# A change to a kernel

A Trainium2 kernel in Tile. Each change is traced through the code before it is run; then its result is given, and at the end why.

## The inputs

From the reference program:

~~~python
D_MODEL = 1024
BATCH = 1
SEQ = 512
DEPTH = 1
CHUNK = 64
N_HEADS_A = 4
HEAD_DIM_A = 64
WIDTH_A = N_HEADS_A * 2 * HEAD_DIM_A
Q_BLOCK = 128
N_HEADS_B = 8
HEAD_DIM_B = 64
WIDTH_B = N_HEADS_B * HEAD_DIM_B
N_PREV_CHUNKS = 8
REL_CLIP = 128
IN_COLS = 3 * WIDTH_A + 3 * WIDTH_B + 2 * D_MODEL
N_EXPERTS = 32
TOP_K = 4
D_FF = 1024
SWIGLU_ALPHA = 1.702
SWIGLU_LIMIT = 7.0
EXPERT_BLOCK = 128
DEEPNORM_ALPHA = (2 * DEPTH) ** 0.25
DEEPNORM_BETA = (8 * DEPTH) ** -0.25
LN_EPS = 1e-5
HEAD_DIM = D_MODEL // 16
NSA_HEADS = 6
NSA_KV_GROUPS = 2
NSA_HPG = NSA_HEADS // NSA_KV_GROUPS
CMP_BLOCK = 32
CMP_STRIDE = 16
CMP_HIDDEN = 2 * HEAD_DIM
SLC_BLOCK = 64
SLC_TOPN = 16
WINDOW = 512
NSA_QBLOCK = 64
FORCE_BONUS = 1000.0
NEG_BIG = -1e30
LB_FLOOR = 1e-30
SB_HEADS = 4
SB_QBLOCK = 128
HG_HEADS = 6
HG_KDIM = HEAD_DIM
HG_VDIM = HEAD_DIM
HG_CHUNK = 64
NUM_BUCKETS = 32
MAX_DISTANCE = 128
D_NSA = NSA_HEADS * HEAD_DIM
D_KV = NSA_KV_GROUPS * HEAD_DIM
D_SB = SB_HEADS * HEAD_DIM
def setup_inputs(seed=0):
    out = dict(first_inputs(seed))
    for name, value in second_inputs(seed + 1).items():
        if name != "x":
            out[name + "_2"] = value
    return out
def setup_inputs(seed=0):
    import zlib
    import numpy as np
    out = dict(_drawn_inputs(seed))
    spreads = {}
    factors = {'b_gate': 8.0,
     'lambda_q1': 24.477,
     'lambda_k1': 3.869,
     'lambda_q2': 4.906,
     'lambda_k2': 6.718,
     'subln_w': 5.452,
     'rel_bias': 8.0,
     'w_branch_b': 3.459,
     'b_router': 8.0,
     'b_exp_in': 8.0,
     'b_exp_out': 8.0,
     'cmp_pos_2': 8.0,
     'w_ck1_2': 5.547,
     'w_ck2_2': 5.529,
     'hg_norm_w_2': 5.943,
     'rel_bias_2': 5.089,
     'ln_b_2': 2.667}
    for name, (base, spread) in spreads.items():
        noise = np.random.default_rng([zlib.crc32(name.encode()), seed]).standard_normal(out[name].shape)
        drawn = base * np.exp(spread * noise) if base else spread * noise
        out[name] = jnp.asarray(drawn.astype(out[name].dtype))
    for name, factor in factors.items():
        out[name] = (out[name] * factor).astype(out[name].dtype)
    return out
~~~

## The kernel

This version passes the check below. Parts that the changes do not touch are left out, as marked.

~~~python
from contextlib import ExitStack
import numpy as np
import concourse.bacc as bacc
import concourse.bass as bass
import concourse.mybir as mybir
import concourse.tile as tile
from concourse._compat import with_exitstack
from concourse.bass_utils import run_bass_kernel_spmd
F32 = mybir.dt.float32
FR = mybir.dt.float32r
BF = mybir.dt.bfloat16
I32 = mybir.dt.int32
U32 = mybir.dt.uint32
AF = mybir.ActivationFunctionType
OP = mybir.AluOpType
AX = mybir.AxisListType
NEG = -1.0e30
ALPHA = 2.0 ** 0.25
NS, NH = 17, 10
LL = 4, 2
CE = 20
LP = 1
HF, SF = 104, 85
GX = 12
OL, OS, OL2, OS2, OE = 1, 1, 3, 1, 26
PK = (0, 2)
GMAX = 7.0 * (1.0 + float(np.tanh(7.0 * 0.851)))
def f(ap):
    return ap.bitcast(F32)
def mix_in(main, fill, nm, nf):
    i = j = 0
    for _ in main:
        i += 1
        while j * nm < i * nf:
            j += 1
            if next(fill, 1):
                break
    for _ in fill:
        pass
class K:
    def __init__(self, tc, ctx, a, out, dbg):
        self.tc, self.nc, self.a, self.out, self.dbg = tc, tc.nc, a, out, dbg
        E = ctx.enter_context
        self.const = E(tc.tile_pool(name="const", bufs=1))
        self.S = E(tc.tile_pool(name="S", bufs=NS))
        self.W = E(tc.tile_pool(name="W", bufs=2))
        self.P = E(tc.tile_pool(name="P", bufs=2, space=bass.MemoryType.PSUM))
        self.D = E(tc.tile_pool(name="D", bufs=1, space=bass.MemoryType.DRAM))
        self.n = 0
        self.ws_init()
    def uid(self, s):
        self.n += 1
        return f"{s}_{self.n}"
    def slot(self, shape, dt=FR, name="s"):
        small = int(np.prod(shape[1:])) <= 1024
        return self.S.tile(shape, dt, name=self.uid(name), tag="H" if small else "S", bufs=NH if small else NS)
    def ps(self, shape, tag, bufs):
        return self.P.tile(shape, F32, name=self.uid(tag), tag=tag, bufs=bufs)
    def mm(self, shape=(128, 512)):
        return self.ps(list(shape), "mm", 4)
    def tp(self, shape=(128, 4, 128)):
        return self.ps(list(shape), "tp", 2)
    def sc(self, shape=(128, 512)):
        return self.ps(list(shape), "sc", 2)
    def w(self, shape, dt, tag, bufs=2):
        return self.W.tile(shape, dt, name=self.uid(tag), tag=tag, bufs=bufs)
    def mm3(self, out, l, r, start, stop, **kw):
        (lh, ll), (rh, rl) = l, r
        mm = self.nc.tensor.matmul
        mm(out, lh, rh, start=start, stop=False, **kw)
        mm(out, lh, rl, start=False, stop=False, **kw)
        mm(out, ll, rh, start=False, stop=stop, **kw)
    def mm3s(self, ops, start, stop):
        for x, y in ((0, 0), (0, 1), (1, 0)):
            for out, l, r in ops:
                self.nc.tensor.matmul(out, l[x], r[y], start=start and x == y, stop=stop and x == 1)
    def split(self, src, hi, lo, scale=1.0):
        nc = self.nc
        nc.scalar.activation(hi, src, AF.Copy, scale=scale)
        if scale == 1.0:
            nc.vector.tensor_tensor(lo, src, f(hi), op=OP.subtract)
        else:
            nc.vector.scalar_tensor_tensor(lo, src, scale, f(hi), op0=OP.mult, op1=OP.subtract)
    def ws_init(self):
        self.plan, self.raws, self.ready = [], [], []
        self.ws_ld = self.ws_sp = self.ws_used = 0
        self.look_l, self.look_s = 2, 1
        self.ws_cap = 1 << 30
    def ws_add(self, shape, *pieces):
        self.plan.append((shape, pieces))
    def ws_cols(self, w, c0, n):
        w3 = w.rearrange("(k p) c -> p k c", p=128)[:, :, c0:c0 + n]
        self.ws_add([128, w3.shape[1], n], (lambda r: r, w3))
    def ws_pump(self, nl, ns):
        nl = min(nl, self.ws_cap, len(self.plan))
        while self.ws_ld < nl:
            shape, pieces = self.plan[self.ws_ld]
            raw = self.slot(shape, F32, "raw")
            for sel, src in pieces:
                self.nc.sync.dma_start(sel(raw), src)
            self.raws.append(raw)
            self.ws_ld += 1
        while self.ws_sp < min(ns, self.ws_ld):
            shape, _ = self.plan[self.ws_sp]
            raw = self.raws[self.ws_sp]
            hi = self.slot(shape, FR, "whi")
            lo = self.slot(shape, FR, "wlo")
            self.split(raw, hi, lo)
            self.raws[self.ws_sp] = None
            self.ready.append((hi, lo))
            self.ws_sp += 1
    def ws_get(self):
        i = self.ws_used
        self.ws_used += 1
        self.ws_pump(i + 1 + self.look_s + self.look_l, i + 1 + self.look_s)
        r = self.ready[i]
        self.ready[i] = None
        return r
    def gb(self, g, b):
        t = self.slot([128, 2, 1024], F32, "gb")
        for i, n in enumerate((g, b)):
            ap = self.a[n]
            self.nc.sync.dma_start(t[:, i, :], bass.AP(tensor=ap.tensor, offset=ap.offset, ap=[[0, 128], [1, 1024]]))
        return t[:, 0, :], t[:, 1, :]
    def consts(self):
        nc, c = self.nc, self.const
        t = self.w([128, 512], I32, "s")
        nc.gpsimd.iota(t[:, :128], pattern=[[1, 128]], base=0, channel_multiplier=-1)
        self.ident = c.tile([128, 128], F32, name="ident")
        nc.vector.tensor_scalar(self.ident, t[:, :128], 0.0, None, op0=OP.is_equal)
        self.ones = c.tile([128, 128], F32, name="ones")
        nc.vector.memset(self.ones, 1.0)
        self.eps = c.tile([128, 1], F32, name="eps")
        nc.vector.memset(self.eps, 1e-5)
        self.mhalf = c.tile([128, 8], F32, name="mhalf")
        nc.vector.memset(self.mhalf, -0.5)
    def dists(self):
        nc = self.nc
        self.dist = self.slot([128, 512], F32, "dist")
        t2 = self.w([128, 512], I32, "s")
        nc.gpsimd.iota(t2, pattern=[[1, 512]], base=-384, channel_multiplier=-1)
        nc.scalar.activation(self.dist, t2, AF.Abs)
# ... lines 143 to 158 left out
    def transp(self, src, i, hi, lo):
        nc = self.nc
        for g in range(2):
            tp = self.tp()
            for k in range(4):
                nc.tensor.transpose(tp[:, k, :], src[:, (4 * g + k) * 128:(4 * g + k + 1) * 128], self.ident)
            self.split(tp, hi[g][:, :, i * 128:(i + 1) * 128], lo[g][:, :, i * 128:(i + 1) * 128])
    def block1(self):
# ... lines 167 to 177 left out
        def gate_cols(n):
            jj, t, x = n // 4, n // 2 % 2, n % 2
            self.ws_cols(w_in, 3072 + t * 1024 + jj * 256 + 128 * x, 128)
# ... lines 181 to 205 left out
        hd = self.D.tile([512, 1024], F32, name="hd")
# ... lines 207 to 214 left out
        def proj_t(ps, w, c):
            for k in range(8):
                self.mm3(ps, (w[0][:, k, c:c + 128], w[1][:, k, c:c + 128]), rt(k), k == 0, k == 7)
                yield
# ... lines 219 to 240 left out
        def scores(qk, i, biases):
            kl = (i + 1) * 128
            sc = [self.sc() for _ in range(2)]
            q = slice(i * 128, i * 128 + 128)
            ps = [slice(0, 64), slice(64, 128)]
            self.mm3s([(sc[s][:, :kl], (qk[p, 0, 0, q], qk[p, 0, 1, q]), (qk[p, 1, 0, :kl], qk[p, 1, 1, :kl]))
                       for s, p in enumerate(ps)], True, True)
            return [self.softmax_exp(sc[s], kl, biases[s][:, 512 - kl:]) for s in range(2)]
# ... lines 249 to 257 left out
            def finish(i, p0):
                self.pT(p0, i, aT)
                yield
                self.pv(o, i, lambda kt: vt[:, kt, vc], aT)
# ... lines 262 to 300 left out
            def finish(i, ps):
                for s, p0 in enumerate(ps):
                    self.pT(p0, i, aTs[s])
                yield
                for s in range(2):
                    self.pv(o[s], i, lambda kt: vt[:, kt, vc], aTs[s])
                    yield
# ... lines 308 to 325 left out
        def gate(n):
            jj, t, x = n // 4, n // 2 % 2, n % 2
            if n % 4 == 0:
                gts[jj] = self.slot([128, 2, 2, 512], F32, "gt")
            ps = self.mm()
            yield from proj_t(ps, self.ws_get(), 0)
            j = 8 * t + 2 * jj + x
            nc.scalar.activation(gts[jj][:, t, x, :], ps, AF.Tanh, scale=0.5, bias=hbg[:, j:j + 1])
# ... lines 334 to 354 left out
        def fill(u):
            if u < 7:
                yield from unit_proj(u + 1)
            for n in range(u, GX if u == 7 else u + 1):
                yield from gate(n)
# ... lines 360 to 374 left out
        sub = c.tile([128, 1], F32, name="sub")
        nc.scalar.dma_start(sub, a["subln_w"].rearrange("(p o) -> p o", o=1))
        bgate = c.tile([128, 16], F32, name="bgate")
        nc.scalar.dma_start(bgate, a["b_gate"])
        lamj = self.w([128, 512], F32, "s")[:, :64]
        lams = c.tile([128, 4], F32, name="lams")
# ... lines 381 to 384 left out
        nlam = c.tile([128, 1], F32, name="nlam")
        nc.vector.scalar_tensor_tensor(nlam, lams[:, 1:2], -0.2, lams[:, 0:1], op0=OP.add, op1=OP.subtract)
        nc.vector.tensor_scalar(sub, sub, 0.8, None, op0=OP.mult)
        hbg = c.tile([128, 16], F32, name="hbg")
        nc.vector.tensor_scalar(hbg, bgate, 0.5, None, op0=OP.mult)
        for u in range(8):
            if u == 2:
                rbd = self.D.tile([128, 8, 384], F32, name="rbd")
                nrb0 = c.tile([128, 8], F32, name="nrb0")
# ... lines 394 to 427 left out
        h1d = self.D.tile([512, 1024], F32, name="h1d")
        self.h1d = h1d
        def sink(i, h1):
            tk = slice(128 * i, 128 * i + 128)
            nc.scalar.dma_start(h1d[tk, :], h1)
            if self.dbg == "h1":
                nc.sync.dma_start(self.out[tk, :], h1)
            self.route(i, h1)
            nc.scalar.activation(self.acc[i // 2][:, i % 2, :], h1, AF.Copy, scale=ALPHA)
# ... lines 437 to 440 left out
        def w_in(e):
            for k in range(8):
                self.ws_add([128, 2048], (lambda r: r, a["w_exp_in"][e, k * 128:(k + 1) * 128, :]))
        def w_out(e):
            for k in range(4):
                self.ws_add([128, 2, 1024], (lambda r: r, a["w_exp_out"][e, k * 256:(k + 1) * 256, :]
                                             .rearrange("(k p) c -> p k c", p=128)))
# ... lines 448 to 454 left out
    def moe_consts(self):
# ... lines 456 to 458 left out
        self.br = c.tile([128, 32], F32, name="br")
# ... lines 460 to 463 left out
        self.iota1 = c.tile([128, 128], F32, name="iota1")
        nc.vector.tensor_copy(self.iota1, it[:, :128])
        self.iota32 = c.tile([128, 32], F32, name="iota32")
# ... lines 467 to 469 left out
        self.tri = c.tile([128, 128], BF, name="tri")
        nc.vector.tensor_scalar(self.tri, it[:, :128], 0.0, None, op0=OP.is_gt)
        self.onesb = c.tile([128, 128], BF, name="onesb")
        nc.vector.memset(self.onesb, 1.0)
        self.pidx = c.tile([128, 1], F32, name="pidx")
        nc.vector.tensor_scalar(self.pidx, it[:, 0:1], -1.0, None, op0=OP.mult)
        self.pbig = c.tile([128, 1], F32, name="pbig")
        nc.vector.tensor_scalar(self.pbig, self.pidx, 65536.0, None, op0=OP.add)
        self.pidx1 = c.tile([128, 1], F32, name="pidx1")
        nc.vector.tensor_scalar(self.pidx1, self.pidx, 1.0, None, op0=OP.add)
        e64 = c.tile([64, 32], FR, name="e64")
# ... lines 481 to 484 left out
        self.selb = c.tile([128, 4, 32], BF, name="selb")
        self.posm = c.tile([128, 4, 32], F32, name="posm")
        self.V = c.tile([128, 4, 32, 4], BF, name="V")
# ... lines 488 to 490 left out
        self.gk = c.tile([128, 4, 4], F32, name="gk")
        self.gate_in = {}
        self.G = c.tile([128, 4, 32], F32, name="G")
        self.ybuf = self.D.tile([2048, 1024], F32, name="ybuf")
        self.identb = c.tile([128, 128], BF, name="identb")
        nc.vector.tensor_copy(self.identb, self.ident)
    def oh4(self, ixf):
        oh = self.w([128, 4, 32], F32, "oh4", 1)
        self.nc.vector.tensor_tensor(oh, self.iota32[:, None, :].to_broadcast([128, 4, 32]),
                                     ixf[:, :, None].to_broadcast([128, 4, 32]), op=OP.is_equal)
        return oh
    def route(self, i, h1):
        nc = self.nc
        hx = self.slot([128, 8, 128], F32, "hx")
        for g in range(2):
            tp = self.tp()
            for k in range(4):
                nc.tensor.transpose(tp[:, k, :], h1[:, (4 * g + k) * 128:(4 * g + k + 1) * 128], self.ident)
            nc.scalar.copy(hx[:, 4 * g:4 * g + 4, :], tp)
        ps = self.sc()
        for k in range(8):
            nc.tensor.matmul(ps[:, :32], hx[:, k, :], self.wr[:, k, :], start=k == 0, stop=k == 7)
        lg = self.w([128, 32], F32, "lg")
        nc.vector.tensor_tensor(lg, ps[:, :32], self.br, op=OP.add)
        mx = self.w([128, 8], F32, "mx", 4)
        nc.vector.max(out=mx, in_=lg)
        ix = self.w([128, 8], U32, "ix")
        nc.vector.max_index(out=ix, in_max=mx, in_values=lg)
        ixf = self.w([128, 4], F32, "ixf", 4)
        nc.vector.tensor_copy(ixf, ix[:, 0:4])
        oh = self.oh4(ixf)
        sel = self.w([128, 32], F32, "sel")
        nc.vector.tensor_reduce(out=sel, in_=oh.rearrange("p j e -> p e j"), axis=AX.X, op=OP.add)
        nc.vector.tensor_copy(self.selb[:, i, :], sel)
        pp = self.sc()
        for j in range(i + 1):
            nc.tensor.matmul(pp[:, :32], self.tri if j == i else self.onesb, self.selb[:, j, :], start=j == 0, stop=j == i)
        nc.vector.scalar_tensor_tensor(self.posm[:, i, :], pp[:, :32], 1.0, sel, op0=OP.add, op1=OP.mult)
        cs = self.w([128, 32], F32, "cs")
        nc.vector.tensor_tensor_scan(cs, sel, self.iota32[:, 0:1].to_broadcast([128, 32]), 0.0, op0=OP.add, op1=OP.add)
        nc.vector.tensor_scalar(self.V[:, i, :, 3], cs, -1.0, 512.0, op0=OP.add, op1=OP.mult)
        nc.vector.tensor_scalar(self.V[:, i, :, 0], self.posm[:, i, :], -1.0, self.pidx1, op0=OP.mult, op1=OP.add)
        self.gate_in[i] = mx, ixf
    def gates_of(self, i):
        nc = self.nc
        mx, ixf = self.gate_in.pop(i)
        nm = self.w([128, 1], F32, "nm")
        nc.vector.tensor_scalar(nm, mx[:, 0:1], -1.0, None, op0=OP.mult)
        g4 = self.w([128, 4], F32, "g4")
        sm = self.w([128, 1], F32, "gsm")
        nc.scalar.activation(g4, mx[:, 0:4], AF.Exp, bias=nm, accum_out=sm)
        nc.vector.reciprocal(sm, sm)
        nc.vector.tensor_scalar(g4, g4, sm, None, op0=OP.mult)
        cm = self.w([128, 4, 4], F32, "cm")
        nc.vector.tensor_tensor(cm, ixf[:, :, None].to_broadcast([128, 4, 4]), ixf[:, None, :].to_broadcast([128, 4, 4]),
                                op=OP.is_gt)
        rk = self.w([128, 4], F32, "rk")
        nc.vector.tensor_reduce(out=rk, in_=cm, axis=AX.X, op=OP.add)
        nc.vector.tensor_tensor(cm, self.iota32[:, 0:4, None].to_broadcast([128, 4, 4]),
                                rk[:, None, :].to_broadcast([128, 4, 4]), op=OP.is_equal)
        nc.vector.tensor_tensor(cm, cm, g4[:, None, :].to_broadcast([128, 4, 4]), op=OP.mult)
        nc.vector.tensor_reduce(out=self.gk[:, i, :], in_=cm, axis=AX.X, op=OP.add)
        oh = self.oh4(ixf)
        nc.vector.tensor_tensor(oh, oh, g4[:, :, None].to_broadcast([128, 4, 32]), op=OP.mult)
        nc.vector.tensor_reduce(out=self.G[:, i, :], in_=oh.rearrange("p j e -> p e j"), axis=AX.X, op=OP.add)
    def moe_bias(self):
        nc, a = self.nc, self.a
        raw = self.slot([64, 2048], F32, "braw")
        for i in range(2):
            nc.scalar.dma_start(raw[32 * i:32 * i + 32, :], a["b_exp_in"])
        self.bin = self.slot([64, 2048], FR, "bin")
        nc.scalar.activation(self.bin, raw, AF.Copy)
        nc.vector.tensor_tensor(raw[32:64, :], raw[32:64, :], f(self.bin[32:64, :]), op=OP.subtract)
        nc.scalar.activation(self.bin[32:64, :], raw[32:64, :], AF.Copy)
        self.bout = self.slot([32, 1024], F32, "bout")
        nc.scalar.dma_start(self.bout, a["b_exp_out"])
        xg = self.slot([128, 2, 1024], F32, "xg")
        nc.gpsimd.memset(xg, 0.0)
        self.xg = [xg[:, i, :] for i in range(2)]
        for i in range(2):
            nc.scalar.dma_start(self.ybuf[1536 + 256 * i:1792 + 256 * i, :].rearrange("(i p) c -> p i c", p=128), xg)
    def acc_bias(self):
        nc = self.nc
        for i in range(4):
            tp = self.tp()
            nc.tensor.transpose(tp[:32, 0, :], self.G[:, i, :], self.ident)
            gT = self.w([32, 128], F32, "gT", 1)
            nc.scalar.copy(gT, tp[:32, 0, :])
            for n in range(2):
                pb = self.sc()
                nsl = slice(512 * n, 512 * n + 512)
                nc.tensor.matmul(pb, gT, self.bout[:, nsl], start=True, stop=True)
                av = self.acc[i // 2][:, i % 2, nsl]
                nc.vector.tensor_tensor(av, av, pb, op=OP.add)
    def onehot(self, e):
        oh = self.w([128, 4, 128], BF, "oh", 1)
        self.nc.vector.tensor_tensor(oh, self.iota1[:, None, :].to_broadcast([128, 4, 128]),
                                     self.posm[:, :, e:e + 1].to_broadcast([128, 4, 128]), op=OP.is_equal)
        return oh
    def moe_index(self, e):
        return self.slots_of(self.onehot(e), [self.V[:, i, e, :] for i in range(4)])
    def slots_of(self, oh, V):
        nc = self.nc
        ps = self.tp()
        for i in range(4):
            nc.tensor.matmul(ps[:, 0, :4], oh[:, i, :], V[i], start=i == 0, stop=i == 3)
        ixf = self.w([128, 2], F32, "sxf")
        nc.vector.tensor_reduce(out=ixf[:, 1:2], in_=ps[:, 0, 0:4], axis=AX.X, op=OP.add)
        nc.vector.tensor_reduce(out=ixf[:, 0:1], in_=ps[:, 0, 0:3], axis=AX.X, op=OP.add)
        ix = self.w([128, 2], I32, "sx", 6)
        nc.vector.tensor_scalar(ix, ixf, self.pbig, None, op0=OP.add)
        return ix.bitcast(U32)
    def moe_gather(self, e, ix):
        nc = self.nc
        xg = self.xg[e % 2]
        nc.gpsimd.indirect_dma_start(out=xg, out_offset=None, in_=self.h1d[:, :],
                                     in_offset=bass.IndirectOffsetOnAxis(ap=ix[:, 0:1], axis=0),
                                     bounds_check=511, oob_is_err=False)
        return xg
    def t128(self, src, scale=1.0):
        nc = self.nc
        xT = [self.slot([128, 8, 128], FR, "xT") for _ in range(2)]
        for g in range(2):
            tp = self.tp()
            for k in range(4):
                nc.tensor.transpose(tp[:, k, :], src[g][:, k * 128:(k + 1) * 128], self.ident)
            ks = slice(4 * g, 4 * g + 4)
            self.split(tp, xT[0][:, ks, :], xT[1][:, ks, :], scale)
        return xT
    def moe_h(self, xT, ones, brow, get):
        nc = self.nc
        hb = [self.mm() for _ in range(4)]
        for n in range(4):
            nc.tensor.matmul(hb[n], ones, brow[:, n * 512:(n + 1) * 512], start=True, stop=False)
        k = n = 0
        while k < 8:
            wh, wl = get()
            for c in range(0, wh.shape[1], 512):
                self.mm3(hb[n], (xT[0][:, k, :], xT[1][:, k, :]), (wh[:, c:c + 512], wl[:, c:c + 512]), False, k == 7)
                k, n = k + n // 3, (n + 1) % 4
        return hb
    def swiglu(self, hb):
        nc = self.nc
        r = []
        for n in range(2):
            t = self.w([128, 512], F32, "s", 2)
            nc.scalar.activation(t, hb[n], AF.Tanh, scale=0.851)
            u = self.w([128, 512], F32, "p", 4)
            nc.scalar.activation(u, hb[2 + n], AF.Identity, bias=1.0)
            nc.vector.scalar_tensor_tensor(t, t, 1.0, hb[n], op0=OP.add, op1=OP.mult)
            nc.vector.tensor_scalar(u, u, 8.0, -6.0, op0=OP.min, op1=OP.max)
            nc.vector.scalar_tensor_tensor(u, t, GMAX, u, op0=OP.min, op1=OP.mult)
            r.append(u)
        return r
    def moe_y(self, aT, get):
        yb = [self.sc() for _ in range(2)]
        k = n = 0
        while k < 8:
            wh, wl = get()
            if len(wh.shape) == 3:
                wh, wl = (x.rearrange("p k c -> p (k c)") for x in (wh, wl))
            for c in range(0, wh.shape[1], 512):
                self.mm3(yb[n], (aT[0][:, k, :], aT[1][:, k, :]), (wh[:, c:c + 512], wl[:, c:c + 512]), k == 0, k == 7)
                k, n = k + n, 1 - n
        return yb
    def y_out(self, yb, ix):
        nc = self.nc
        y = self.slot([128, 1024], F32, "h4")
        for n in range(2):
            nc.scalar.copy(y[:, n * 512:n * 512 + 512], yb[n])
        self.moe_scatter(y, ix)
    def moe_scatter(self, y, ix):
        self.nc.gpsimd.indirect_dma_start(out=self.ybuf[:, :], out_offset=bass.IndirectOffsetOnAxis(ap=ix[:, 1:2], axis=0),
                                          in_=y, in_offset=None, bounds_check=2047, oob_is_err=False)
    def plane(self, k):
        r = []
        for i in range(4):
            yp = self.slot([128, 1024], F32, "yp")
            self.nc.gpsimd.dma_start(yp, self.ybuf[k * 512 + i * 128:k * 512 + i * 128 + 128, :])
            r.append(yp)
        return k, r
    def combine(self, k, yp):
        for i in range(4):
            av = self.acc[i // 2][:, i % 2, :]
            if k in PK:
                self.nc.scalar.activation(yp[i], yp[i], AF.Copy, scale=self.gk[:, i, k:k + 1])
                self.nc.gpsimd.tensor_tensor(av, av, yp[i], op=OP.add)
            else:
                self.nc.vector.scalar_tensor_tensor(av, yp[i], self.gk[:, i, k:k + 1], av, op0=OP.mult, op1=OP.add)
    def count(self):
        nc, c = self.nc, self.const
        pc = self.sc()
        for i in range(4):
            nc.tensor.matmul(pc[:, :32], self.onesb, self.selb[:, i, :], start=i == 0, stop=i == 3)
        self.xb = xb = c.tile([128, 32], F32, name="xb")
        nc.vector.tensor_scalar(xb, pc[:, :32], 128.0, None, op0=OP.is_gt)
        for n in (256.0, 384.0):
            nc.vector.scalar_tensor_tensor(xb, pc[:, :32], n, xb, op0=OP.is_gt, op1=OP.add)
        self.nx = c.tile([128, 2], F32, name="nx")
        nc.vector.tensor_reduce(out=self.nx[:, 0:1], in_=xb, axis=AX.X, op=OP.add)
        nxi = c.tile([128, 2], I32, name="nxi")
        nc.vector.tensor_copy(nxi[:, 0:1], self.nx[:, 0:1])
        self.nxi = nxi
    def overflow(self, free):
        nc, a = self.nc, self.a
        n = nc.values_load(self.nxi[0:1, 0:1], min_val=0, max_val=16)
        with self.tc.If(n > 0):
            with self.tc.For_i(0, n, 1) as j:
                t = self.slot([128, 256], F32, "ovf")
                jf, ef, bf, ecol = (t[:, x:x + 1] for x in range(4))
                cum, le, oe = t[:, 32:64], t[:, 64:96], t[:, 96:128]
                nc.vector.tensor_copy(jf, self.iota32[:, bass.ds(j, 1)])
                nc.vector.tensor_tensor_scan(cum, self.xb, self.iota32[:, 0:1].to_broadcast([128, 32]), 0.0, op0=OP.add, op1=OP.add)
                nc.vector.tensor_scalar(le, cum, jf, None, op0=OP.is_le)
                nc.vector.tensor_reduce(out=ef, in_=le, axis=AX.X, op=OP.add)
                nc.vector.tensor_tensor(le, le, self.xb, op=OP.mult)
                nc.vector.tensor_reduce(out=bf, in_=le, axis=AX.X, op=OP.add)
                nc.vector.tensor_tensor(bf, jf, bf, op=OP.subtract)
                nc.vector.tensor_scalar(bf, bf, 1.0, 128.0, op0=OP.add, op1=OP.mult)
                ei = self.w([128, 1], I32, "ovi", 1)
                nc.vector.tensor_copy(ei, ef)
                er = nc.sync.value_load(ei[0:1, 0:1], min_val=0, max_val=31)
                nc.vector.tensor_scalar(oe, self.iota32, ef, None, op0=OP.is_equal)
                pr = t[:, 128:256].rearrange("p (i e) -> p i e", i=4)
                pos = t[:, 4:8]
                oeb = oe[:, None, :].to_broadcast([128, 4, 32])
                nc.vector.tensor_tensor(pr, self.posm, oeb, op=OP.mult)
                nc.vector.tensor_reduce(out=pos, in_=pr, axis=AX.X, op=OP.add)
                nc.vector.tensor_scalar(pos, pos, bf, None, op0=OP.subtract)
                oh = self.w([128, 4, 128], BF, "oh", 1)
                nc.vector.tensor_tensor(oh, self.iota1[:, None, :].to_broadcast([128, 4, 128]),
                                        pos[:, :, None].to_broadcast([128, 4, 128]), op=OP.is_equal)
                V = self.w([128, 4, 4], BF, "ovV", 1)
                nc.vector.tensor_copy(V, self.V[:, :, 0, :])
                nc.vector.tensor_scalar(V[:, :, 0], pos, -1.0, self.pidx1, op0=OP.mult, op1=OP.add)
                nc.vector.tensor_tensor(pr, self.V[:, :, :, 3], oeb, op=OP.mult)
                nc.vector.tensor_reduce(out=t[:, 8:12], in_=pr, axis=AX.X, op=OP.add)
                nc.vector.tensor_copy(V[:, :, 3], t[:, 8:12])
                ix = self.slots_of(oh, [V[:, i, :] for i in range(4)])
                x = self.moe_gather(free, ix)
                xT = self.t128([x[:, :512], x[:, 512:]])
                nc.vector.tensor_scalar(ecol, self.pidx, 32.0, -32.0, op0=OP.is_ge, op1=OP.mult)
                nc.vector.tensor_tensor(ecol, ecol, self.pidx, op=OP.add)
                e64 = self.w([64, 2], FR, "ove", 1)
                nc.vector.tensor_scalar(e64[:, 0:1], ecol[:64, :], ef[:64, :], None, op0=OP.is_equal)
                w1 = a["w_exp_in"][bass.ds(er, 1)].rearrange("o (k p) c -> p (o k) c", p=128)
                w2 = a["w_exp_out"][bass.ds(er, 1)].rearrange("o (k p) c -> p (o k) c", p=128)
                it = iter([w[:, k, c:c + 512] for w in (w1, w2) for k in range(8) for c in range(0, w.shape[2], 512)])
                def get():
                    raw, hi, lo = self.w([128, 512], F32, "bias", 3), self.w([128, 512], FR, "p", 4), self.w([128, 512], FR, "p", 4)
                    nc.sync.dma_start(raw, next(it))
                    self.split(raw, hi, lo)
                    return hi, lo
                hb = self.moe_h(xT, e64[:, 0:1].to_broadcast([64, 128]), self.bin, get)
                aT = self.t128(self.swiglu(hb), 0.5)
                self.y_out(self.moe_y(aT, get), ix)
    def moe(self):
        nc = self.nc
        self.look_l, self.look_s = LL
        self.ws_cap = self.moe_end
        self.ws_pump(self.ws_used + 5, self.ws_used + 1)
        ix, xg, xT = {}, {}, {}
        for e in range(2):
            ix[e] = self.moe_index(e)
            xg[e] = self.moe_gather(e, ix[e])
        x0 = xg.pop(0)
        xT[0] = self.t128([x0[:, :512], x0[:, 512:]])
        aT = None
        def y(e):
            self.y_out(self.moe_y(aT, self.ws_get), ix.pop(e))
        for e in range(32):
            if e == OE:
                self.overflow(e % 2)
            if e + 2 < 32:
                ix[e + 2] = self.moe_index(e + 2)
                xg[e + 2] = self.moe_gather(e + 2, ix[e + 2])
            if e == CE:
                self.block2_consts()
            if e == 1:
                for i in range(4):
                    self.gates_of(i)
                self.acc_bias()
                self.count()
            pl = {30: (0,), 31: (1,)}.get(e, ())
            if e == 31:
                oh = self.onehot(31)
                tp = self.tp()
                for i in range(4):
                    nc.tensor.matmul(tp[:, i, :], oh[:, i, :], self.identb, start=True, stop=True)
                ohT = self.slot([128, 512], FR, "ohT")
                nc.scalar.copy(ohT, tp.rearrange("p i t -> p (i t)"))
                y(30)
            pl = [self.plane(k) for k in pl]
            hb = self.moe_h(xT.pop(e), self.e64[:, e:e + 1].to_broadcast([64, 128]), self.bin, self.ws_get)
            for x in pl:
                self.combine(*x)
            r = self.swiglu(hb)
            if 0 < e < 31:
                y(e - 1)
            if e == 31:
                pl = [self.plane(k) for k in (2, 3)]
            aT = self.t128(r, 0.5)
            if e + 1 < 32:
                x1 = xg.pop(e + 1)
                xT[e + 1] = self.t128([x1[:, :512], x1[:, 512:]])
        self.ws_cap = self.moe_end + 2
        yb = self.moe_y(aT, self.ws_get)
        for x in pl:
            self.combine(*x)
        yt = self.slot([128, 2, 1024], FR, "yt")
        for n in range(2):
            nsl = slice(512 * n, 512 * n + 512)
            self.split(yb[n], yt[:, 0, nsl], yt[:, 1, nsl])
        def last(i):
            for n in range(2):
                nsl = slice(512 * n, 512 * n + 512)
                ps = self.mm()
                for x in range(2):
                    nc.tensor.matmul(ps, ohT[:, 128 * i:128 * i + 128], yt[:, x, nsl], start=x == 0, stop=x == 1)
                av = self.acc[i // 2][:, i % 2, nsl]
                nc.vector.scalar_tensor_tensor(av, ps, self.G[:, i, 31:32], av, op0=OP.mult, op1=OP.add)
        self.moe_last = last
    def softmax_exp(self, sc, kl, bias):
        nc = self.nc
        s = self.w([128, 512], F32, "s", 2)
        mn = self.w([128, 1], F32, "mn", 4)
        nc.vector.tensor_tensor_reduce(s[:, :kl], sc[:, :kl], bias, op0=OP.add, op1=OP.min, scale=1.0, scalar=3e38,
                                       accum_out=mn)
        p = self.w([128, 512], F32, "p", 4)
        sm = self.w([128, 1], F32, "sm", 6)
        nc.scalar.activation(p[:, :kl], s[:, :kl], AF.Exp, scale=-1.0, bias=mn, accum_out=sm)
        return p, sm
    def pT(self, p, i, aT):
        tp = self.tp()
        for kt in range(i + 1):
            self.nc.tensor.transpose(tp[:, kt, :], p[:, kt * 128:(kt + 1) * 128], self.ident)
        kl = 128 * i + 128
        self.nc.scalar.copy(aT[:, i, :kl], tp.rearrange("p k t -> p (k t)")[:, :kl])
    def pv(self, o, i, v, aT, start=True, stop=True):
        for kt in range(i + 1):
            self.nc.tensor.matmul(o[:, i * 128:(i + 1) * 128], v(kt), aT[:, i, kt * 128:(kt + 1) * 128],
                                  start=start and kt == 0, stop=stop and kt == i)
    def block2_plan(self):
        w, a = self.a["w_in_2"], self.a
        c0 = 0
        for n in [256] * 2 + [128] * 10 + [256, 128, 18] + [128] * 4 + ["w_ck1_2", "w_cv1_2"] + [128] * 11:
            if isinstance(n, str):
                for x in range(2):
                    self.ws_add([128, 8, 128], (lambda r: r, a[n][1024 * x:1024 * x + 1024].rearrange("(k p) c -> p k c", p=128)))
            else:
                self.ws_cols(w, c0, n)
                c0 += n
        for n in range(4):
            self.ws_cols(a["w_out_2"], n * 256, 256)
    def block2_consts(self):
        nc, c, a = self.nc, self.const, self.a
        cs = self.slot([128, 512], F32, "cst")
        nc.scalar.dma_start(cs, a["cst"][:, 0:512])
        self.tmask = c.tile([128, 6, 64], mybir.dt.uint8, name="tmask")
        nc.vector.tensor_copy(self.tmask.rearrange("p a b -> p (a b)"), cs[:, :384])
        self.triI = c.tile([128, 128], F32, name="triI")
        nc.vector.tensor_copy(self.triI, cs[:, 384:512])
        lb = c.tile([128, 6, 3], F32, name="lb")
        nc.scalar.dma_start(lb[:, 0, :], a["hg_lb_2"])
        self.hnw = c.tile([128, 3], F32, name="hnw")
        nc.scalar.dma_start(self.hnw, a["hg_norm_w_2"])
        tt, ts = nc.vector.tensor_tensor, nc.vector.tensor_scalar
        tt(lb[:, 1, :], lb[:, 0, :], lb[:, 0, :], op=OP.subtract)
        nc.scalar.activation(lb[:, 1, :], lb[:, 1, :], AF.Exp)
        nc.vector.reciprocal(lb[:, 2, :], lb[:, 1, :])
        tt(lb[:, 1, :], lb[:, 1, :], lb[:, 2, :], op=OP.mult)
        tt(lb[:, 1, :], lb[:, 1, :], lb[:, 1, :], op=OP.subtract)
        ts(lb[:, 2, :], lb[:, 1, :], 1e-30, None, op0=OP.max)
        ts(lb[:, 4, :], lb[:, 1, :], -1.0, 1.0, op0=OP.mult, op1=OP.add)
        nc.scalar.activation(lb[:, 5, :], lb[:, 4, :], AF.Ln)
        self.lb = lb
    def block2_bias(self):
        nc, c, a = self.nc, self.const, self.a
        t5 = self.slot([32, 384], F32, "t5")
        nc.scalar.dma_start(t5, a["t5"])
        tb = self.w([32, 6], F32, "tb", 1)
        nc.scalar.dma_start(tb, a["rel_bias_2"])
        vec = self.slot([128, 4, 384], F32, "vec")
        self.t5d = self.D.tile([128, 6, 384], F32, name="t5d")
        self.t5f = c.tile([128, 6], F32, name="t5f")
        for h in range(6):
            ps = self.sc()
            nc.tensor.matmul(ps[:, :384], tb[:, h:h + 1].to_broadcast([32, 128]), t5, start=True, stop=True)
            v = vec[:, h % 4, :]
            nc.scalar.activation(v, ps[:, :384], AF.Copy, scale=-1.0)
            nc.gpsimd.memset(v[:, 256:], -NEG)
            nc.vector.tensor_copy(self.t5f[:, h:h + 1], v[:, 0:1])
            nc.scalar.dma_start(self.t5d[:, h, :], v)
        tz = self.slot([128, 6, 256], F32, "tz")
        d = self.t5d
        nc.scalar.dma_start(tz, bass.AP(tensor=d.tensor, offset=d.offset + 127, ap=[[6 * 384 - 1, 128], [384, 6], [1, 256]]))
        bc = self.slot([128, 3, 4, 2, 32], F32, "biasc")
        nc.gpsimd.memset(bc, -NEG)
        for i, (n0, n1, c0) in enumerate(((0, 7, 159), (0, 15, 31), (7, 23, 15), (15, 31, 15))):
            for s in range(2):
                nc.gpsimd.tensor_copy(bc[:, :, i, s, n0:n1], tz[:, 3 * s:3 * s + 3, c0:c0 + 16 * (n1 - n0 - 1) + 1:16])
                if n0:
                    nc.gpsimd.tensor_copy(bc[:, :, i, s, 0:n0], self.t5f[:, 3 * s:3 * s + 3, None].to_broadcast([128, 3, n0]))
        self.biasc = bc
    def block2(self):
        nc, a = self.nc, self.a
        TT, TS, STT, ACT = nc.vector.tensor_tensor, nc.vector.tensor_scalar, nc.vector.scalar_tensor_tensor, nc.scalar.activation
        t2c = self.slot([128, 896], F32, "t2c")
        self.pmask, self.smask, self.sbig, self.m01 = t2c[:, :128], t2c[:, 128:256], t2c[:, 256:384], t2c[:, 384:]
        nc.sync.dma_start(t2c, a["cst"][:, 512:])
        xTh = [self.slot([128, 4, 512], FR, "xTh") for _ in range(2)]
        xTl = [self.slot([128, 4, 512], FR, "xTl") for _ in range(2)]
        x2d = self.D.tile([512, 1024], F32, name="x2d")
        g, b = self.gb("ln2_g", "ln2_b")
        rt = lambda k: (xTh[k // 4][:, k % 4, :], xTl[k // 4][:, k % 4, :])
        rtt = lambda k, i: (xTh[k // 4][:, k % 4, i * 128:(i + 1) * 128], xTl[k // 4][:, k % 4, i * 128:(i + 1) * 128])
        self.look_l, self.look_s = 1, 1
        self.ws_cap = len(self.plan)
        T = {}
        def hv_proj(i, w):
            ps = self.mm()
            for x in range(2):
                for k in range(8):
                    self.mm3(ps[:, 256 * x:256 * x + 256], rtt(k, i), (w[x][0][:, k, :], w[x][1][:, k, :]), k == 0, k == 7)
            nc.scalar.copy(T["hv"][:, i, :], ps)
        for i in range(4):
            self.moe_last(i)
        for i in range(4):
            x2 = self.slot([128, 1024], F32, "h4")
            self.ln(self.acc[i // 2][:, i % 2, :], g, b, x2)
            nc.scalar.dma_start(x2d[i * 128:(i + 1) * 128, :], x2)
            if self.dbg == "x2":
                nc.sync.dma_start(self.out[i * 128:(i + 1) * 128, :], x2)
            self.transp(x2, i, xTh, xTl)
            if i == 0:
                T["hv"] = self.slot([128, 4, 512], F32, "hv")
                whv = [self.ws_get() for _ in range(2)]
            else:
                hv_proj(i - 1, whv)
        hv_proj(3, whv)
        if self.dbg == "x2":
            return
        def proj_t(n=128):
            w = self.ws_get()
            ps = self.mm()
            for k in range(8):
                self.mm3(ps[:n], (w[0][:, k, :], w[1][:, k, :]), rt(k), k == 0, k == 7)
                yield
            self.pj = ps
        def P_fq(j):
            T["hj", j] = self.slot([128, 4, 512], F32, "hj")
            yield from proj_t()
            nc.vector.tensor_copy(T["hj", j][:, 0, :], self.pj)
            yield from proj_t()
            nc.scalar.copy(T["hj", j][:, 1, :], self.pj)
        def P_stick():
            for n, sc in (("sq", 0.125), ("sk", 1.0)):
                T[n] = self.slot([128, 2, 2, 512], FR, n)
                for j in range(2):
                    yield from proj_t()
                    self.split(self.pj, T[n][:, 0, j, :], T[n][:, 1, j, :], scale=sc)
            T["sv"] = self.slot([128, 4, 256], F32, "sv")
            w = self.ws_get()
            for i2 in range(2):
                ps = self.mm()
                for i in range(2):
                    for k in range(8):
                        self.mm3(ps[:, 256 * i:256 * i + 256], rtt(k, 2 * i2 + i), (w[0][:, k, :], w[1][:, k, :]),
                                 k == 0, k == 7)
                        if k % 2:
                            yield
                nc.scalar.copy(T["sv"][:, 2 * i2:2 * i2 + 2, :], ps.rearrange("p (i d) -> p i d", i=2))
        def P_v():
            T["v"] = self.slot([128, 2, 4, 128], F32, "nv")
            yield from proj_t()
            t = self.w([128, 512], F32, "p", 4)
            nc.scalar.copy(t, self.pj)
            tp = self.tp()
            for i in range(4):
                nc.tensor.transpose(tp[:, i, :], t[:, 128 * i:128 * i + 128], self.ident)
            nc.scalar.copy(T["v"][:, 1], tp)
            nc.gpsimd.tensor_copy(T["v"][:, 0], T["hv"][:, :, 384:512])
            T["g"] = self.w([128, 4, 18], F32, "ng", 1)
            yield from proj_t(18)
            t = self.w([128, 512], F32, "p", 4)
            nc.scalar.activation(t[:18], self.pj[:18], AF.Tanh, scale=0.5)
            tp = self.tp()
            for i in range(4):
                nc.tensor.transpose(tp[:, i, :18], t[:18, 128 * i:128 * i + 128], self.ident[:18, :18])
            TS(T["g"], tp[:, :, :18], 0.5, 0.5, op0=OP.mult, op1=OP.add)
            T["k"] = self.slot([128, 2, 2, 512], FR, "nk")
            for t in range(2):
                yield from proj_t()
                self.split(self.pj, T["k"][:, t, 0, :], T["k"][:, t, 1, :])
        def P_compress():
            Ys = []
            pos = self.w([128, 16], F32, "pos", 1)
            nc.sync.dma_start(pos, a["cmp_pos_2"])
            for t in range(2):
                yield from proj_t()
                Yr = self.slot([128, 16, 2, 32], F32, "Yr")
                Y = self.slot([128, 16, 2, 64], FR, "Y")
                Yv = Y.rearrange("p j x (g n) -> p x j g n", g=2)
# ... lines 994 to 1043 left out
        def P_nq():
            nq = [self.slot([128, 2, 2, 512], FR, "nq") for j in range(2)]
            T["nq"] = [nq[j // 2][:, j % 2] for j in range(3)]
            for j in range(3):
                yield from proj_t()
                self.split(self.pj, T["nq"][j][:, 0, :], T["nq"][j][:, 1, :], scale=-0.125)
        def silu(dst):
            t = self.w([128, 512], F32, "s", 2)
            ACT(t, self.pj, AF.Tanh, scale=0.5)
            STT(dst, t, 1.0, self.pj, op0=OP.add, op1=OP.mult)
        mT = {}
        def mslot(j):
            q = j // 4
            if q not in mT:
                mT[q] = self.slot([128, 4, 512], FR, "mTh"), self.slot([128, 4, 512], FR, "mTl")
            return mT[q][0][:, j % 4, :], mT[q][1][:, j % 4, :]
        def P_zh():
            for j in range(3):
                yield from proj_t()
                z = self.slot([128, 512], F32, "z")
                silu(z)
                tp = self.tp()
                for c in range(4):
                    nc.tensor.transpose(tp[:, c, :], T["ho"][:, j, 128 * c:128 * c + 128], self.ident)
                t = self.w([128, 512], F32, "p", 4)
                STT(t, tp.rearrange("p c t -> p (c t)"), self.hnw[:, j:j + 1], z, op0=OP.mult, op1=OP.mult)
                self.split(t, *mslot(5 + j), scale=0.5)
        def P_z():
            z4, z1 = self.slot([128, 4, 512], F32, "z4"), self.slot([128, 512], F32, "z1")
            T["z"] = [z4[:, x, :] for x in range(4)] + [z1]
            for j in range(5):
                yield from proj_t()
                silu(T["z"][j])
        def mix(j, o):
            t = self.w([128, 512], F32, "p", 4)
            for s in range(2):
                hp = slice(64 * s, 64 * s + 64)
                TT(t[hp], T["z"][j][hp], o[s][hp], op=OP.mult)
            self.split(t, *mslot(j), scale=0.5)
        def hgrn():
            T["ho"] = self.slot([128, 3, 512], F32, "ho")
            lb = self.lb
            for j in range(3):
# ... lines 1087 to 1096 left out
                B = f_
# ... lines 1098 to 1121 left out
                for lv in range(6):
                    half = 2 << lv
                    L = S4[:, 2 + lv % 2, :]
# ... lines 1125 to 1127 left out
                    R = Bv[:, :, 0, half - 1:half].to_broadcast([128, 4 * nb, half])
# ... lines 1129 to 1146 left out
                QK = self.slot([128, 2, 512], F32, "hw")
# ... lines 1148 to 1154 left out
                D = self.w([128, 4], F32, "hD")
# ... lines 1156 to 1163 left out
                S = self.w([128, 128], F32, "hS", 2)
# ... lines 1165 to 1167 left out
                for c in range(4):
                    cs = slice(128 * c, 128 * c + 128)
                    if c < 3:
                        U = self.sc()
# ... lines 1172 to 1196 left out
            def pair():
                return self.slot([128, 2, 512], F32, "sa"), self.slot([128, 2, 768], F32, "sb")
            def at(p, kt, x=slice(None)):
                return p[kt > 0][:, x, c0[kt]:c0[kt] + 512 - 128 * kt]
# ... lines 1201 to 1293 left out
                def finish(i, br, ps):
                    for s, p0 in enumerate(ps):
                        self.pT(p0, i, aTs[br][s])
                    yield
                    for s in range(2):
                        self.pv(o[s], i, lambda kt: T["v"][:, br, kt, :], aTs[br][s], False, br == 1 and i == 3)
                        yield
# ... lines 1301 to 1324 left out
        def chain(*gs):
            for x in gs:
                yield from x
# ... lines 1328 to 1371 left out
def tile_kernel(ctx: ExitStack, tc: tile.TileContext, a, out, dbg=None):
    k = K(tc, ctx, a, out, dbg)
    k.block1()
    if dbg not in ("attn", "merged", "h1"):
        k.moe()
        k.block2()
# ... lines 1378 to 1389 left out
    def pair(c0):
        return [c0 + 64 * h + d for h in (0, 3, 1, 4, 2, 5) for d in range(64)]
    def span(c0, n):
        return list(range(c0, c0 + n))
# ... lines 1394 to 1422 left out
def build(arrs, out_shape=(512, 1024), dbg=None):
    nc = bacc.Bacc("TRN2", target_bir_lowering=False, num_devices=1)
    aps = {}
    for n, v in arrs.items():
        aps[n] = nc.dram_tensor(f"in_{n}_dram", v.shape, mybir.dt.from_np(v.dtype), kind="ExternalInput").ap()
    o = nc.dram_tensor("out_0_dram", out_shape, F32, kind="ExternalOutput").ap()
    with tile.TileContext(nc) as tc:
        tile_kernel(tc, aps, o, dbg)
    return nc
def kernel(**inputs):
    arrs = lay_out(inputs)
    nc = build(arrs)
    r = run_bass_kernel_spmd(nc, [{f"in_{n}_dram": v for n, v in arrs.items()}], core_ids=[0])
    return r.results[0]["out_0_dram"].reshape(1, 512, 1024)
~~~

## The check

Each version is built for the chip and then run in the instruction-level simulator with its race detector on. The run must end, and the outputs must be finite and agree with the reference within bounds. A version can fail by a data race, a semaphore race, a deadlock, NaN or inf, wrong values, a read of memory that it has not written, or a refusal by the build. The simulator fills memory that was never written with NaN and refuses most reads of bytes that still belong to an earlier tile. Tile gives a tile its slot at its first write; tiles of one tag take their slots in the order in which the code first writes them, while other ready work may be reordered; a deadlock over slots is found when the kernel is built. The race detector takes semaphore waits and drains, with what follows from them, as order. Queue order serves between TensorE's matmuls and transposes, except in the row-tile case below; on another engine it does not order a compute instruction's write after an earlier compute instruction's read, whatever the distance. It also counts as data races, when nothing orders them, two engines on one PSUM bank and 32-partition quadrant, reads included; two matmuls from different row tiles of one tiling mode into one bank and quadrant; and two Pool instructions in which different Q7 cores both read or both write the same 16 partitions, the cores being counted from each operand's start partition. A wait on an engine's compute instruction covers its earlier compute instructions. Most reads of SBUF or PSUM bytes last written under another tensor's name are refused, padding included.

## Change 1, to the kernel above

~~~diff
--- before.py
+++ after.py
@@ -690,10 +690,10 @@
         nc.vector.tensor_reduce(out=self.nx[:, 0:1], in_=xb, axis=AX.X, op=OP.add)
         nxi = c.tile([128, 2], I32, name="nxi")
         nc.vector.tensor_copy(nxi[:, 0:1], self.nx[:, 0:1])
-        self.nxi = nxi
+        self.n_over = nc.values_load(nxi[0:1, 0:1], min_val=0, max_val=16)
     def overflow(self, free):
         nc, a = self.nc, self.a
-        n = nc.values_load(self.nxi[0:1, 0:1], min_val=0, max_val=16)
+        n = self.n_over
         with self.tc.If(n > 0):
             with self.tc.For_i(0, n, 1) as j:
                 t = self.slot([128, 256], F32, "ovf")
@@ -750,20 +750,20 @@
         self.ws_cap = self.moe_end
         self.ws_pump(self.ws_used + 5, self.ws_used + 1)
         ix, xg, xT = {}, {}, {}
+        def ahead(e):
+            if e < 32:
+                ix[e] = self.moe_index(e)
+                xg[e] = self.moe_gather(e, ix[e])
         for e in range(2):
-            ix[e] = self.moe_index(e)
-            xg[e] = self.moe_gather(e, ix[e])
+            ahead(e)
         x0 = xg.pop(0)
         xT[0] = self.t128([x0[:, :512], x0[:, 512:]])
         aT = None
         def y(e):
             self.y_out(self.moe_y(aT, self.ws_get), ix.pop(e))
         for e in range(32):
-            if e == OE:
-                self.overflow(e % 2)
-            if e + 2 < 32:
-                ix[e + 2] = self.moe_index(e + 2)
-                xg[e + 2] = self.moe_gather(e + 2, ix[e + 2])
+            if e != OE:
+                ahead(e + 2)
             if e == CE:
                 self.block2_consts()
             if e == 1:
@@ -790,6 +790,9 @@
             if e == 31:
                 pl = [self.plane(k) for k in (2, 3)]
             aT = self.t128(r, 0.5)
+            if e == OE:
+                self.overflow(e % 2)
+                ahead(e + 2)
             if e + 1 < 32:
                 x1 = xg.pop(e + 1)
                 xT[e + 1] = self.t128([x1[:, :512], x1[:, 512:]])
~~~

### Trace

1. Hunks in order.
- `count`: `self.nxi = nxi` becomes `self.n_over = nc.values_load(nxi[0:1, 0:1], ...)`. The register load moves from e = 26 to e = 1. It touches const tile `nxi` and registers.
- `overflow`: `n = self.n_over`.
- `moe` head: new helper `ahead(e)` wraps `moe_index` and `moe_gather`. It touches tags "oh", "tp", "sxf", "sx" and the buffer `self.xg[e % 2]`.
- Loop top: the `overflow` call leaves, and `ahead(e + 2)` is skipped at e == OE = 26.
- Loop bottom: at e = 26, `self.overflow(0)` and `ahead(28)` follow `aT = self.t128(r, 0.5)` and precede the transpose of `xg[27]`. This touches, among others, `self.xg[0]`, tags "H", "S", "mm", "tp", "sc", "s", "p", "bias", "sx" and DRAM `ybuf`.

2. The moved load. Are the bytes written before they are read? `nc.vector.tensor_copy(nxi[:, 0:1], self.nx[:, 0:1])` stands one line above the load and writes [0:1, 0:1] under the name `nxi`. `count` runs at e == 1 and `overflow` at e == 26, so `self.n_over` exists when it is read. The value then lives in registers across the unrolled iterations 1 to 26. The only other printed register loads (`er`, the loop index `j`) are inside `overflow`. The indirect DMAs take immediate `bounds_check` values. Register demand in between is small.

3. `ahead`. Calls: `ahead(0)`, `ahead(1)`, then e+2 for e = 0..25 (2..27), 28 at the bottom of e = 26, and 29, 30, 31 at e = 27..29. At e = 30 and 31, `if e < 32` drops 32 and 33. Every expert 0..31 is gathered once, as before. `ix[28]` is popped by `y(28)` at e = 29, and `xg[28]` at the bottom of e = 27. Both exist by then.

4. Is `self.xg[0]` free when the overflow gathers into it? `moe_gather(free, ix)` with free = 0 writes `xg[:, 0, :]`.
- Expert 26's rows were gathered there at the top of e = 24. They were read by `t128` at the bottom of e = 25 into `xT[26]`.
- `xg[27]` sits in buffer 1, gathered at the top of e = 25 and read after the overflow. The overflow does not touch buffer 1.
- `ahead(28)` writes buffer 0 after the overflow, in program order. Its reader is the bottom of e = 27.
- At e = 27 the top `ahead(29)` writes buffer 1, after the read of `xg[27]` at the bottom of e = 26.

Each write follows the last read of the old contents in trace order, on one tile that Tile tracks. No expert's rows are lost.

5. Stale rows in buffer 0. With `oob_is_err=False`, unused slots keep earlier data. The tile was zeroed by `nc.gpsimd.memset(xg, 0.0)` and afterwards holds `h1d` rows, so it is finite. The scatter index for such slots carries the `pbig` offset of 65536 and exceeds `bounds_check=2047`, so those rows are dropped.

6. PSUM tiles live at the new position. Tags: "mm" 4, "tp" 2, "sc" 2, which makes 8 banks.
- `hb` (four "mm") of expert 26 has its last readers in `swiglu`, before the overflow.
- `yb` (two "sc") of `y(25)` is read by the two `nc.scalar.copy` in `y_out`, also before it.
- The two "tp" tiles of `t128(r, 0.5)` are read by `split`.

No PSUM tile has a reader after the `If`, so the body's four "mm", two "sc" and rotating "tp" tiles find free slots.

7. W-pool tags.
- "p" (4): `r` holds two tiles until `t128(r, 0.5)` transposes them, which is just before the overflow. Inside, `get` takes two per call, and `swiglu` takes two that `t128` consumes before `moe_y` calls `get` again.
- "s" (2): both are released inside `swiglu`.
- "oh" (1): the last one came from `ahead(27)` and was consumed by `slots_of`.
- "sx" (6): `y(25)` has popped `ix[25]`, so `ix[26]` and `ix[27]` are live, plus one inside. That makes 3, one fewer than the 4 at the old position.

8. Tag "H" (NH = 10; `slot` picks it for at most 1024 elements per partition). Does the body starve?
- Old position, live across the `If`: `xT[26]` (2 tiles) and `aT` of expert 25 (2 tiles), total 4.
- New position: `xT.pop(26)` has been consumed by `moe_h`, and `xT[27]` is not yet made. `aT` of expert 26 is live (2 tiles) until `y(26)` at e = 27. `bout` ([32, 1024]) had its last read in `acc_bias` at e = 1.
- The body allocates `t` (1), `xT` (2), `aT` (2) and `y` (1), total 6.

The sum is 2 + 6 = 8 against 4 + 6 = 10 before. Any H tiles held by left-out lines are common to both. `block2_consts` at e = 20 releases `cs` at once. The new position has two more free slots.

9. Tag "S" (NS = 17). The weight stream runs ahead by `look_s` = 2 split pairs (4 tiles) and `look_l` = 4 raw tiles, plus `bin` and `xg`: 10 of 17. Between the old and new position lie twelve `ws_get` calls (8 for `moe_h`, 4 for `y(25)`), and the look-ahead depth is the same after each. Expert tiles are [128, 2048] or [128, 2, 1024], both "S". The plan order is in moe_plan, which is left out. The order of `ws_get` calls is unchanged by the diff, since the overflow uses its own `get`. The body's `self.slot` calls are all H-sized.

10. Name `aT`. The overflow's `aT` is a local of `overflow`. The closure `y(e)` reads `moe`'s `aT`, still expert 26's at e = 27. The values are untouched.

11. `ybuf`. The overflow's scatter now comes after the scatter of `y(25)` and before that of `y(26)`. The rows differ, since each (plane, token) pair belongs to one expert slot. Both DMAs name `self.ybuf[:, :]`, a pool tile, so Tile places a wait between them. The Trainium skill, DMA: Bandwidth & Descriptors, warns that sharing a queue is not a substitute for waiting on the first DMA's completion, so that tracked dependency is what counts. The first `plane` read is at e = 30, after all of these. Overflow inputs `xb`, `posm`, `V` and `bin` were written at e ≤ 1.

12. Neighbours. On GpSimd, the scatter of `y(25)` (SBUF read of `y`) precedes the body's gather into `xg[0]`; they touch different tiles. After the `If`, gather 28 overwrites buffer 0, which the body's PE transposes read. That is a cross-engine write after read on one tile, covered by tracking. The gather now also sits just before the transposes of `xg[27]`, which read columns `xg[:, 1, :]`, disjoint from `xg[:, 0, :]`.

13. Weighing. No certain fault was found. Slot pressure on "H" and "sx" falls, PSUM is empty at the `If`, and the gather order is preserved. The riskiest new access is the overflow's gather into `self.xg[0]`. It is closed by `xT[e + 1] = self.t128(...)` at e = 25, which has read the buffer, and by `ahead(e + 2)` being deferred until after `overflow`. A smaller risk is the register value held from e = 1 to e = 26, where the printed lines show nothing that rewrites it. The forecast is a pass.

Verdict before the run: it passes the check (chance of passing: 85 in 100).

### Result

The version passed the check.

## Why change 1 passed

A near version deadlocked:

~~~text
DeadlockException: Deadlock detected!
Tile hS_3137_15620 (needed by I-15621, InstMemset from kernel.py::1168) is waiting for a slot of tag 'hS' of pool 'W' (bufs=2); all of that tag's slots are held by hS_3047_14941, hS_3092_15256.
Tile p_2472_12174 (needed by I-12087, BassTileConditionalBlock from kernel.py::697) is waiting for a slot of tag 'p' of pool 'W' (bufs=4); only 2 of that tag's slots are held (by p_2437_11995, p_2439_12002), but this control-flow block can't start until as many are free as its body uses.
[cut]
~~~

From that version to this one:

~~~diff
--- before.py
+++ after.py
@@ -788,10 +788,10 @@
             if 0 < e < 31:
                 y(e - 1)
+            if e == 31:
+                pl = [self.plane(k) for k in (2, 3)]
+            aT = self.t128(r, 0.5)
             if e == OE:
                 self.overflow(e % 2)
                 ahead(e + 2)
-            if e == 31:
-                pl = [self.plane(k) for k in (2, 3)]
-            aT = self.t128(r, 0.5)
             if e + 1 < 32:
                 x1 = xg.pop(e + 1)
~~~

The deciding rule comes from the message, not from a skill page: a control-flow block "can't start until as many are free as its body uses". The `If` body in `overflow` cycles tag "p" (bufs=4). Each `get` takes `hi` and `lo`, and `swiglu` takes two `u` tiles.

Outside the block, expert 26's `r = self.swiglu(hb)` holds two "p" tiles. Their last readers are the transposes in `aT = self.t128(r, 0.5)`.

In the near version `self.overflow(e % 2)` stands before that line. The block I-12087 waits for "p" slots held by p_2437_11995 and p_2439_12002, likely the two tiles of `r`. Two slots are free, which is too few. The readers that would release the other two are traced after the block. They write "tp" tiles, a tag the body uses too, and tiles of one tag are first written in code order, so they cannot run ahead of the block; the `If` is scheduled as a unit, so they cannot run inside it. The `hS` wait is likely later work stalled behind the block; the memset that needs the tile is left out.

This version calls `overflow` after `aT = self.t128(r, 0.5)`, so both tiles are released and no printed "p" tile is live across the block. In the original kernel the call stood at the loop top, after the previous trip's `t128(r, 0.5)`, which gave the same protection. The pass is a build and simulator result; the chip was not run.

The trace in hindsight. Step 7 decided it: "`r` holds two tiles until `t128(r, 0.5)` transposes them, which is just before the overflow". It did not state the message's rule on free slots at block start, and step 13 ranked the `self.xg[0]` gather as riskiest instead of tag "p".

Some steps rested on left-out lines or a guess: step 2 (register demand), step 9 (its 10 of 17 omits `self.acc`, whose allocation is not printed) and step 11 (where `moe_bias` is called). Tag "bias" was named in step 1 and never counted.

The pass settles slot supply at build and the early `values_load` in the simulator. It does not show whether the body ran with n > 0.

To carry over. When a `tc.If` or `tc.For_i` block is moved, take each pool tag its body uses and list the tiles written before the block and read after it. The slots left free must cover the slots that the body uses, apart from those already held by tiles written before the block that the body itself uses, or the build deadlocks where the readers that would release the others cannot run ahead of the block.
